# A change to a kernel

A Trainium2 kernel in raw Bass. Each change is traced through the code before it is run; then its result is given, and at the end why.

## The inputs

From the reference program:

~~~python
D_MODEL = 1024
BATCH = 1
SEQ = 128
DEPTH = 2
DEC_BATCH = 1
DEC_SEQ = 512
PAST_LEN = 128
GRID_W = 64
ROPE_BASE = 10000.0
EPS = 1e-6
Q_BLOCK = 128
DA_HEADS = 4
DA_DH = 64
DA_OUT = DA_HEADS * 2 * DA_DH
MLA_HEADS = 8
MLA_Q_RANK = 256
MLA_KV_RANK = 128
MLA_NOPE = 64
MLA_ROPE = 32
MLA_V = 64
MLA_OUT = MLA_HEADS * MLA_V
SWA_HEADS = 8
SWA_KV_HEADS = 2
SWA_DH = 64
WINDOW = 128
W_BLOCK = 128
SWA_OUT = SWA_HEADS * SWA_DH
IN_SIZES = (DA_OUT, DA_OUT, DA_OUT, MLA_Q_RANK, MLA_KV_RANK, MLA_ROPE,
            SWA_HEADS * SWA_DH, SWA_KV_HEADS * SWA_DH, SWA_KV_HEADS * SWA_DH)
IN_COLS = 3 * DA_OUT + MLA_Q_RANK + MLA_KV_RANK + MLA_ROPE + SWA_HEADS * SWA_DH + 2 * SWA_KV_HEADS * SWA_DH
N_EXPERTS = 16
EXPERT_FF = 1024
CAPACITY_FACTOR = 2
kernel_name = 'hybrid_flow_prefix_diffmla_swa_ec'
~~~

The reference program's inputs, by name, type and shape:

~~~text
x_prompt: float32 [1, 128, 1024]
x_sample: float32 [1, 512, 1024]
cache_da_k: float32 [1, 2, 128, 4, 128]
cache_da_v: float32 [1, 2, 128, 4, 128]
cache_mla_ckv: float32 [1, 2, 128, 128]
cache_mla_krope: float32 [1, 2, 128, 32]
cache_swa_k: float32 [1, 2, 128, 2, 64]
cache_swa_v: float32 [1, 2, 128, 2, 64]
c: float32 [1, 1024]
c_ctx: float32 [1024]
w_ada: float32 [2, 1024, 6144]
b_ada: float32 [2, 6144]
norm1: float32 [2, 1024]
norm2: float32 [2, 1024]
w_in: float32 [2, 1024, 2720]
da_lq1: float32 [2, 64]
da_lk1: float32 [2, 64]
da_lq2: float32 [2, 64]
da_lk2: float32 [2, 64]
da_subln: float32 [2, 128]
mla_q_norm: float32 [2, 256]
mla_w_qb: float32 [2, 256, 768]
mla_kv_norm: float32 [2, 128]
mla_w_kvb: float32 [2, 128, 1024]
swa_sink: float32 [2, 8]
w_gate: float32 [2, 1024, 3072]
w_br_da: float32 [2, 512, 1024]
w_br_mla: float32 [2, 512, 1024]
w_br_swa: float32 [2, 512, 1024]
w_o: float32 [2, 1024, 1024]
w_router: float32 [2, 1024, 16]
w_ff1: float32 [2, 16, 1024, 1024]
w_ff3: float32 [2, 16, 1024, 1024]
w_ff2: float32 [2, 16, 1024, 1024]
final_norm: float32 [1024]
~~~

## The kernel

This version passes the check below. Parts that the changes do not touch are left out, as marked.

~~~python
import math
from contextlib import ExitStack
import numpy as np
import concourse.bass as bass
from concourse import mybir
FP32 = mybir.dt.float32
FP32R = mybir.dt.float32r
ALU = mybir.AluOpType
ACT = mybir.ActivationFunctionType
AX = mybir.AxisListType
P = 128
D = 1024
KT = D // P
DEPTH = 2
NLAT, NPR, NCTX = 512, 128, 128
T = NLAT + NPR
# ... lines 17 to 19 left out
KEYS = NLAT + NCTX + NPR
KEY_TILES = KEYS // P
# ... lines 22 to 24 left out
DA_H, DH = 4, 64
QR, KVR, MROPE, MNOPE, MV, MH = 256, 128, 32, 64, 64, 8
MQ = MNOPE + MROPE
SW_H, SW_KV = 8, 2
BR = 512
IN_COLS = 3 * BR + QR + KVR + MROPE + SW_H * DH + 2 * SW_KV * DH
MLA_AT = 3 * BR
SWQ_AT = MLA_AT + QR + KVR + MROPE
SWK_AT = SWQ_AT + SW_H * DH
SWV_AT = SWK_AT + SW_KV * DH
NE, FF = 16, 1024
CAP_L, CAP_P = 2 * NLAT // NE, 2 * NPR // NE
CAP = CAP_L + CAP_P
PAIRS = NE // 2
SLOTS_P = NE * CAP_P
NEG = -1.0e30
# ... lines 41 to 46 stand in the diff
        out[name] = (at, at + width)
        at += width
    return out, at
CONST, CONST_COLS = _layout([
    ("ident", P), ("swap", P), ("swap32", MROPE), ("ones", P), ("mask", 4 * P),
# ... lines 52 to 55 left out
def shape_constants():
# ... lines 57 to 66 left out
    put("swap32", slice(MNOPE, MQ), swap[:MROPE, :MROPE])
    put("ones", slice(0, P), 1.0)
    before = np.where(p[None, :] >= p[:, None], 0.0, NEG)
    after = np.where(p[None, :] <= p[:, None], 0.0, NEG)
# ... lines 71 to 81 left out
    a64 = angles(DH)
    a64 = np.concatenate([a64, a64])
    a32 = angles(MROPE)
    put("cos64", slice(0, P), np.cos(a64))
    put("sin64", slice(0, P), np.sin(a64))
    put("cos32", slice(MNOPE, MQ), np.cos(a32))
    put("sin32", slice(MNOPE, MQ), np.sin(a32))
# ... lines 89 to 95 left out
def chunk_plan():
    loads, frees, at = [], [], {}
    blocks = iter(range(len(ADA)))
    def block(l, kind, c0, width=512):
        loads.append((l, kind, 0, c0, width))
        loads.append((l, kind, HALF, c0, width))
        return [len(loads) - 2, len(loads) - 1]
    def dense(l, name, kind, c0, width=512):
        at[l, name] = len(loads)
        frees.extend(block(l, kind, c0, width))
# ... lines 106 to 117 left out
    for l in range(DEPTH):
# ... lines 119 to 121 left out
        for name, b in (("da_v", 2), ("da_q", 0), ("da_k", 1)):
            dense(l, name, "in", b * BR)
        gates(l, 0, "br_da")
        dense(l, "mla_in", "in", MLA_AT, QR + KVR + MROPE)
        dense(l, "sw_q", "in", SWQ_AT)
        for kind, width in (("qb", MH * MQ), ("kvb", MH * (MNOPE + MV))):
# ... lines 128 to 131 left out
        dense(l, "sw_kv", "in", SWK_AT, 2 * SW_KV * DH)
# ... lines 133 to 140 left out
    for n in range(len(loads)):
        s = n if n < RING else slots[frees[n - RING]]
# ... lines 143 to 148 left out
CHUNKS, AT, SLOT, USE = chunk_plan()
assert PAIR_CHUNKS % RING == 0
# ... lines 151 to 162 left out
MM, _mm_dense = _turns([
    ("norm1", 1), ("da_v", TT), ("da_q", 4), ("da_k_rot", 12), ("da_s", 2 * DA_N),
    ("da_out", 16), ("mla_in", 10), ("kr_rot", 1), ("mla_v", KEY_TILES),
# ... lines 166 to 182 left out
SW_Q = [MM["mla_in"] + n for n in (4, 6, 8, 9)]
MLA_NORM = [MM["mla_in"] + n for n in (5, 7)]
# ... lines 185 to 188 left out
H_TILES, H_AT = [], {}
def _h_tiles(name, turns, chunks, cols):
    H_AT[name] = len(H_TILES)
    for t_, c_, (c0, width) in zip(turns, chunks, cols):
        H_TILES.append((t_, c_, c0, width))
_four = [(m * P, P) for m in range(4)]
def _gate_chunks(g):
    return [("gate", g, m // 4) for m in range(KT)]
_h_tiles("da_q", [MM["da_q"] + m for m in range(4)], [("da_q",)] * 4, _four)
_h_tiles("da_k", DA_K, [("da_k",)] * 4, _four)
_h_tiles("da_gate", [MM["da_out"] + 2 * m for m in range(KT)], _gate_chunks(0), _four * 2)
_h_tiles("mla_in", [MM["mla_in"] + m for m in range(4)], [("mla_in",)] * 4, _four[:3] + [(3 * P - MNOPE, MQ)])
_h_tiles("sw_q", SW_Q, [("sw_q",)] * 4, _four)
_h_tiles("mla_gate", [MM["mla_out"] + 2 * m for m in range(KT)], _gate_chunks(1), _four * 2)
_h_tiles("sw_kv", [SW_K, SW_V], [("sw_kv",)] * 2, _four[:2])
_h_tiles("sw_gate", [MM["sw_out"] + 2 * m for m in range(KT)], _gate_chunks(2), _four * 2)
H_N = len(H_TILES)
def h_tile(l, q):
    turn, place, c0, width = H_TILES[q]
    return turn, AT[(l, *place)] if len(place) > 1 else AT[l, place[0]], c0, width
# ... lines 209 to 211 left out
UK = HALF // UNITS
# ... lines 213 to 251 left out
def build(nc, a):
    ctx = ExitStack()
    with ctx:
# ... lines 255 to 262 left out
        def rounded(name, host, at, shape):
            return nc.alloc_sbuf_tensor_at(name, shape, FP32R, offset=place[host] + 4 * at)
# ... lines 265 to 270 left out
        ring = [sb(f"ring{i}", [P, HALF, 512]) for i in range(RING)]
        x = sb("x", [P, KT, T])
        h = sb("h", [P, KT, T])
        merged = sb("merged", [P, KT, T])
        tok = merged[:, :, :].rearrange("p k t -> p (k t)").rearrange("p (t c) -> p t c", c=D)
# ... lines 276 to 284 stand in the diff
        const = sb("const", [P, CONST_COLS])
        rows = sb("rows", [NROWS, P])
        cols = sb("cols", [P, NROWS])
        mod = sb("mod", [P, 48, 2])
# ... lines 289 to 292 left out
        bc = sb("bc", [P, 4 * DH + SW_H + 2])
# ... lines 294 to 317 left out
        da_q, da_k = view(0, 4, T), view(2560, 4, KEYS)
# ... lines 319 to 324 left out
        cq, ckv = view(0, 2, T), view(1280, KEYS)
        ml_v = view(2048, KEY_TILES, 512)
        ml_q = [view(5120 + i * T, T) for i in range(2)]
        ml_k = [view(6400 + i * KEYS, KEYS) for i in range(2)]
        ml_o = view(7936, 4, T)
        ml_p = [view(at, T) for at in (10496, 11136, 14912)]
        sw_q, sw_kraw = view(12288, 4, T), view(2560, KEYS)
        sw_k = view(3328, 2, KEYS)
        sw_v = view(4864, KEY_TILES, SW_KV * DH)
        sw_vraw = view(6656, T)
# ... lines 335 to 337 left out
        w_lo = [rounded(f"w_lo{i}", "scratch", 2048 + i * UK * 512, [P, UK, 512]) for i in range(SPLITS)]
        w_hi = [rounded(f"w_hi{i}", "h", i * UK * 512, [P, UK, 512]) for i in range(SPLITS)]
        x_hi = [rounded("xa_hi", "scratch", 6144, [P, KT, CAP]), rounded("xb_hi", "scratch", 7424, [P, KT, P])]
        x_lo = [rounded("xa_lo", "scratch", 6784, [P, KT, CAP]), rounded("xb_lo", "scratch", 8448, [P, KT, P])]
        hid = view(9472, FF)
        hid_hi = [rounded("hida_hi", "h", 2 * CHUNK, [P, KT, P]), rounded("hidb_hi", "merged", 3 * D, [P, KT, P])]
        hid_lo = [rounded("hida_lo", "scratch", 10496, [P, KT, P]), rounded("hidb_lo", "merged", 4 * D, [P, KT, P])]
        ye_hi = rounded("ye_hi", "scratch", 11520, [P, D])
        ye_lo = rounded("ye_lo", "pt", 0, [P, D])
# ... lines 347 to 349 left out
        hot_t = rounded("hot_t", "scratch", 14592, [P, NLAT])
# ... lines 351 to 363 left out
        mm = [ctx.enter_context(nc.psum_tensor(f"mm{i}", [P, 1024], FP32)) for i in range(2)]
        tp = ctx.enter_context(nc.psum_tensor("tp", [P, 1024], FP32))
        oo = [ctx.enter_context(nc.psum_tensor(f"oo{i}", [P, 512], FP32)) for i in range(2)]
        slot_in = [sem(f"slot{i}_in") for i in range(RING)]
        chunks_free = sem("chunks_free")
        mm_full = [sem(f"mm{i}_full") for i in range(2)]
        mm_empty = [sem(f"mm{i}_empty") for i in range(2)]
# ... lines 371 to 397 left out
        h_hi_ready, h_lo_ready = sem("h_hi_ready"), sem("h_lo_ready")
# ... lines 399 to 423 left out
        def wait_mm_empty(eng, l, j, e=None):
            eng.wait_ge(mm_empty[j % 2], mm_count(l, j, e))
        def wait_mm_read(eng, l, j, e=None):
            eng.wait_ge(mm_empty[j % 2], mm_count(l, j, e) + 1)
# ... lines 428 to 448 left out
            before, after = [t - 1] * (t > 0), [t + 1] * (t < LT - 1)
            return before + [t, LT] + after, 0 if before else P
        def sw_slot(u, what, m=0, n=1):
            lo = 10 * (u % 4) + 2 * ("max", "neg", "sum", "sink", "weight").index(what) + m
# ... lines 453 to 458 stand in the diff
        def pair_part(l, e, m):
            return l * LAYER_UNITS + e * PAIR_UNITS + (m + 1)
        def pair_used(l, e, p):
# ... lines 462 to 464 left out
        def ada_plan(l, g):
            begin, copied, turned, kept = [[[] for _ in range(KT)] for _ in range(4)]
            for mb in range(2):
                for i, n in enumerate(gate_blocks(l, g, mb)):
                    for step, table in enumerate((begin, copied, turned, kept)):
# ... lines 470 to 473 left out
        def _(sp):
# ... lines 475 to 477 left out
            def chunk_source(l, kind, k0, c0, width):
# ... lines 479 to 485 left out
                return a[w][l, r0:r0 + HALF * P, c0:c0 + width].rearrange("(k p) c -> p k c", p=P)
            def chunk_target(kind, to, width):
                if kind == "qb":
                    return to[:, :, :].rearrange("p k c -> p (k c)")[:, 0:2 * MH * MQ].rearrange(
                        "p (k c) -> p k c", k=2)
                if kind == "kvb":
                    return to[:, :, :].rearrange("p k c -> p (k c)")[:, 0:MH * (MNOPE + MV)]
                return to[:, :, 0:width]
            for l in range(DEPTH):
# ... lines 495 to 503 left out
                for i, key in enumerate(("da_lq1", "da_lk1", "da_lq2", "da_lk2")):
                    sp.dma_start(bc[:, i * DH:(i + 1) * DH], a[key][l].partition_broadcast(P)).then_inc(small_in, 16)
                sp.dma_start(bc[:, 4 * DH:4 * DH + SW_H], a["swa_sink"][l].partition_broadcast(P)).then_inc(small_in, 16)
                sp.dma_start(bc[:, 4 * DH + SW_H:], a["lam"][l].partition_broadcast(P)).then_inc(small_in, 16)
# ... lines 508 to 511 left out
                def load(i):
                    of, kind, k0, c0, width = CHUNKS[i]
                    sp.wait_ge(chunks_free, i + 1)
                    sp.dma_start(chunk_target(kind, chunk(i), width),
                                 chunk_source(of, kind, k0, c0, width)).then_inc(slot_in[SLOT[i]], 16)
                first = AT["ada", 0] if l == 0 else AT[l, "da_v"]
                for i in range(first, first + RING):
# ... lines 519 to 522 left out
                sp.dma_start(ctx_in[:, KVR + MNOPE:KVR + MQ], a["cache_mla_krope"][0, l]).then_inc(ctx_kin, 16)
# ... lines 524 to 526 left out
                for i in range(first + RING, AT[l, "da_q"]):
# ... lines 528 to 530 left out
                for i in range(max(first + RING, AT[l, "da_q"]), AT[l, "sw_kv"]):
# ... lines 532 to 538 left out
                for n, tiles in enumerate((slice(0, 2), slice(2, KT))):
                    sp.dma_start(x[:, tiles, :], a["x_spill"][:, tiles, :]).then_inc(x_back[n], 16)
                load(AT[l, "pairs"] - 1)
                with sp.Fori(0, PAIRS) as e:
# ... lines 543 to 545 left out
                    for half, blocks in ((0, hidden), (1, hidden), (0, out), (1, out)):
                        for w, c0 in blocks:
                            for k0 in (0, HALF):
                                sp.wait_ge(chunks_free, e * PAIR_CHUNKS + (i + 1))
                                sp.dma_start(chunk(i)[:, :, :],
                                             a[w][l, 2 * e + half, k0 * P:(k0 + HALF) * P, c0:c0 + 512]
                                             .rearrange("(k p) c -> p k c", p=P)).then_inc(slot_in[SLOT[i]], 16)
# ... lines 553 to 560 left out
        def _(pool):
            pool.sem_inc(chunks_free, RING)
# ... lines 563 to 566 left out
            for l in range(DEPTH):
# ... lines 568 to 597 left out
                consumed(MM["mla_in"] + 3, 2)
# ... lines 599 to 610 left out
                for u in range(SW_PAIRS):
                    width = len(sw_tiles(u // SW_P)[0]) * P
                    pool.wait_ge(sw_weight, l * SW_PAIRS + u + 1)
                    for m in range(2):
                        last = pool.tensor_scalar(sw_p[u % 3][m][:, 0:width], sw_p[u % 3][m][:, 0:width],
                                                  sw_slot(u, "weight", m), 1.0, ALU.mult, ALU.mult)
# ... lines 617 to 640 left out
        def _(pe):
# ... lines 642 to 656 left out
            def norm_of_x(l, turn, n):
                pe.wait_ge(sum_ready, n)
                wait_mm_empty(pe, l, turn)
                for lo, hi in ((0, 512), (512, T)):
                    last = pe.matmul(mm[turn % 2][:, lo:hi], ones, tmp[2][:, lo:hi], start=True, stop=True)
                last.then_inc(mm_full[turn % 2], 1)
            def norm_sum(l, turn, sq0, used0, tiles):
                wait_mm_empty(pe, l, turn)
                for k in range(tiles):
                    pe.wait_ge(sq_ready, l * PER_LAYER["sq_ready"] + (sq0 + k + 1))
                    for lo, hi in ((0, 512), (512, T)):
                        last = pe.matmul(mm[turn % 2][:, lo:hi], ones, tmp[k % 2][:, lo:hi],
# ... lines 669 to 673 left out
            def weight(i, k, c0, c1):
                return chunk(i + k // HALF)[:, k % HALF, c0:c1]
            def ada_begin(n):
                if n >= 2:
                    pe.wait_ge(ada_done, n - 1)
                for half in range(2):
                    i = AT["ada", n] + half
                    wait_chunk(pe, i)
                    for kk in range(HALF):
                        last = pe.matmul(oo[n % 2][32 * kk:32 * (kk + 1), 0:512], c_t[:, half * HALF + kk, :],
                                         chunk(i)[:, kk, :], start=(half == 0), stop=(half == 1),
                                         tile_position=(0, 32 * kk))
                last.then_inc(ada_full, 1)
            def ada_turn(n):
                pe.wait_ge(ada_read, n + 1)
                for m in range(4):
                    last = pe.matmul(oo[n % 2][:, 2 * m:2 * m + 2], ada_sum[:, m * P:(m + 1) * P], c_("parts"),
                                     start=(m == 0), stop=(m == 3), skip_group_check=True)
# ... lines 692 to 698 stand in the diff
                    pe.wait_ge(dw_ready, l * 2 * H_N + (u + 1))
                    for kk in range(HALF):
# ... lines 701 to 711 stand in the diff
                for m in range(KT):
                    c = AT[l, "gate", g, m // 4]
                    if m % 4 == 0:
# ... lines 715 to 721 left out
                    product(mm[(j + 1) % 2], lambda k: weight(c + 2, k, m0, m0 + P), lambda k: o_t[:, k, :], 4)\
# ... lines 723 to 727 left out
            def values(l, c, turn, c0, width, before):
                for t in range(TT):
                    j = turn + t
                    wait_mm_empty(pe, l, j)
                    for k in range(KT):
                        if t == 0:
                            before(k)
                        last = pe.matmul(mm[j % 2][:, 0:width], h[:, k, t * P:(t + 1) * P],
                                         weight(c, k, c0, c0 + width), start=(k == 0), stop=(k == KT - 1))
# ... lines 737 to 743 left out
            def latent_keys(t):
                return [(0, 512, 0), (512, T, 512)] if t < LT else [(T, KEYS, 0)]
# ... lines 746 to 753 left out
            for l in range(DEPTH):
# ... lines 755 to 777 left out
                def da_rotate(m):
                    src = da_q[:, m, 0:NLAT] if m < 4 else da_k[:, m - 4, 0:NLAT]
                    j = DA_ROT[m]
                    wait_mm_read(pe, l, MM["da_q"] + m if m < 4 else DA_K[m - 4])
# ... lines 782 to 785 left out
                for m in range(4):
                    da_rotate(m)
                    product_h(l, H_AT["da_k"] + m)
# ... lines 789 to 791 left out
                for m in range(4):
                    last = pe.transpose(tp[:, m * P:(m + 1) * P], da_k[:, m, T:KEYS], ident)
# ... lines 794 to 799 left out
                def da_score(i):
# ... lines 801 to 805 left out
                    for lo, hi, at in pieces:
                        for m in range(2):
                            r = slice(m * DH, (m + 1) * DH)
# ... lines 809 to 844 left out
                pe.transpose(tp[0:MQ, P:2 * P], ctx_in[:, KVR:KVR + MQ], ident).then_inc(t_full, 1)
                wait_chunks(l, AT[l, "mla_in"], 2)
                for m in range(4):
                    product_h(l, H_AT["mla_in"] + m)
                wait_chunks(l, AT[l, "sw_q"], 2)
# ... lines 850 to 856 left out
                wait_mm_read(pe, l, MM["mla_in"] + 3)
# ... lines 858 to 872 left out
                def project_head(hd, piece):
# ... lines 874 to 877 left out
                    if piece == 0:
                        product(mm[j % 2][0:MQ, :], lambda k: wqb[:, k, hd * MQ:(hd + 1) * MQ],
                                lambda k: cq[:, k, :], 2).then_inc(mm_full[j % 2], 1)
# ... lines 881 to 885 left out
                    else:
                        pe.matmul(mm[j % 2][MNOPE:MQ, 0:NLAT], c_("swap32", slice(MNOPE, MQ)),
                                  ml_q[hd % 2][MNOPE:MQ, 0:NLAT], start=True, stop=True).then_inc(mm_full[j % 2], 1)
# ... lines 889 to 892 left out
                pe.transpose(tp[:, P:P + MROPE], ml_k[0][MNOPE:MQ, T:KEYS],
                             ident[MNOPE:MQ, MNOPE:MQ]).then_inc(t_full, 1)
# ... lines 895 to 960 left out
                pe.transpose(tp[:, 0:P], sw_kraw[:, T:KEYS], ident).then_inc(t_full, 1)
# ... lines 962 to 1112 left out
                def job(q, e, last_pair, before=None):
# ... lines 1114 to 1119 left out
                    for c in range(JOB_UNITS):
# ... lines 1121 to 1126 left out
                        for kk in range(UK):
                            k = (c % (2 * UNITS)) * UK + kk
                            for i, (a_, b_) in enumerate(((hi, w_lo), (lo, w_hi), (hi, w_hi))):
                                last = pe.matmul(out[0:rows_, bank:bank + 512], a_[:, k, 0:rows_],
                                                 b_[n % SPLITS][:, kk, :], start=(k == 0 and i == 0),
# ... lines 1132 to 1175 left out
        def _(act):
            def copy(out, in_, scale=1.0):
                return act.activation(out, in_, ACT.Copy, scale=scale)
            def squares(l, tiles, sq0, used0, src):
                for k in range(tiles):
                    if k >= 2:
                        act.wait_ge(sq_used, l * PER_LAYER["sq_used"] + (used0 + k - 1))
                    act.activation(tmp[k % 2][:, :], src(k), ACT.Square).then_inc(sq_ready, 1)
            def squares_of_x(l, sq0, used0, tile_ready):
                for k in range(KT):
# ... lines 1186 to 1188 left out
                    act.activation(tmp[k % 2 if k else 2][:, :], x[:, k, :], ACT.Square).then_inc(sq_ready, 1)
            def first_rstd(l, n):
                act.wait_ge(var_ready, l * PER_LAYER["var_ready"] + (n + 1))
                act.activation(rstd[:, :], tmp[2][:, :], ACT.Ln)
                act.drain()
                act.activation(rstd[:, :], rstd[:, :], ACT.Exp, scale=-0.5).then_inc(r0_ready, 1)
# ... lines 1195 to 1200 left out
            def hi_of_tile(l, q):
                _, c, c0, width = h_tile(l, q)
                for half in range(2):
# ... lines 1204 to 1210 left out
                    copy(dw_hi[u % 2][:, :, 0:width], chunk(c + half)[:, :, c0:c0 + width]).then_inc(dw_hi_ready, 1)
# ... lines 1212 to 1216 left out
            def gates(l, g, turn, turned, q0):
                _, copied, _, _ = ada_plan(l, g)
                for m in range(KT):
                    j = turn + 2 * m
                    for n in copied[m]:
                        ada_copy(n)
                    if q0 + m + 1 < H_N:
                        hi_of_tile(l, q0 + m + 1)
# ... lines 1225 to 1231 stand in the diff
                act.wait_ge(nm_ready, l * NM_LAYER + (i + 1))
                wait_mm_full(act, l, j)
                act.activation(out, mm[j % 2][:, 0:width], ACT.Exp, bias=stat[:, sum_at:sum_at + 1],
                               accum_out=stat[:, sum_at + 16:sum_at + 17])
            for l in range(DEPTH):
                act.wait_ge(cols_ready, l + 1)
                if l == 0:
                    lo, hi = ROWS["c"][0], ROWS["c_ctx"][1]
                    act.activation(silu_t[:, :], cols[:, lo:hi], ACT.Exp, scale=-1.0).then_inc(silu_e, 1)
                act.wait_ge(lam_e, l + 1)
                act.activation(lam[:, 2:4], lam[:, 0:2], ACT.Exp).then_inc(lam_e_done, 1)
# ... lines 1243 to 1252 left out
                wait_t_full(act, l, TR["da_ctx"])
                copy(da_k[:, :, NLAT:T], tp[:, 0:512].rearrange("p (m t) -> p m t", m=4)).then_inc(t_empty, 1)
                hi_of_tile(l, 0)
# ... lines 1256 to 1262 stand in the diff
                    copy(da_v[:, t if t < LT else PRT + 1, :], mm[j % 2][:, 0:512]).then_inc(mm_empty[j % 2], 1)
                for m in range(4):
# ... lines 1265 to 1278 stand in the diff
                copy(new_out[:, :], tp[:, 0:512]).then_inc(t_empty, 1)
                wait_t_read(act, l, TR["da_new"])
                act.dma_start(a["new_da_k"][0, l].rearrange("t h d -> t (h d)"), new_out[:, :]).then_inc(new_sent, 16)
# ... lines 1282 to 1284 left out
                def turn_out_da(t):
                    wait_t_full(act, l, TR["da"] + DA_TO[t])
                    copy(da_q[:, :, t * P:(t + 1) * P], tp[:, 0:512].rearrange("p (m t) -> p m t", m=4),
                         lam[:, 7:8]).then_inc(t_empty, 1)
                def da_exps(i):
                    maps, _ = da_maps(i)
                    for m in range(2):
                        wait_mm_read(act, l, MM["da_s"] + 2 * i + m)
                        act.activation(maps[m], maps[m], ACT.Exp, bias=da_slot(i, "neg", m), scale=-1.0,
# ... lines 1294 to 1306 left out
                act.activation(da_r0, da_r0, ACT.Exp, scale=-0.5).then_inc(rs_done, 1)
# ... lines 1308 to 1310 left out
                wait_t_full(act, l, TR["mla_ctx"])
                copy(ckv[:, NLAT:T], tp[:, 0:P])
                copy(ml_k[0][MNOPE:MQ, NLAT:T], tp[MNOPE:MQ, P:2 * P]).then_inc(t_empty, 1)
                for m in range(2):
# ... lines 1315 to 1331 stand in the diff
                    j = SW_Q[m]
# ... lines 1333 to 1339 stand in the diff
                act.activation(tmp[0][:, 0:NLAT], ckv[:, 0:NLAT], ACT.Square)
                act.activation(tmp[0][:, NLAT:T], ckv[:, T:KEYS], ACT.Square).then_inc(sq_ready, 1)
                sw_q_in(1)
                first_rstd(l, 2)
                sw_q_in(2)
                sw_q_in(3)
                for t in range(KEY_TILES):
                    j = MM["mla_v"] + t
                    wait_mm_full(act, l, j)
                    copy(ml_v[:, t, :], mm[j % 2][:, 0:512]).then_inc(mm_empty[j % 2], 1)
                wait_t_full(act, l, TR["mla_new"])
                act.wait_ge(new_sent, l * NEW_STORES * 16 + 16)
                copy(new_out[:, 0:P + MROPE], tp[:, 0:P + MROPE]).then_inc(t_empty, 1)
                wait_t_read(act, l, TR["mla_new"])
                act.dma_start(a["new_mla_ckv"][0, l], new_out[:, 0:P]).then_inc(new_sent, 16)
                act.dma_start(a["new_mla_krope"][0, l], new_out[:, P:P + MROPE]).then_inc(new_sent, 16)
                def head_in(hd, piece):
                    j = mla_prep(hd, piece)
                    wait_mm_full(act, l, j)
                    if piece == 0:
                        copy(ml_q[hd % 2][0:MQ, :], mm[j % 2][0:MQ, 0:T], MQ ** -0.5).then_inc(mm_empty[j % 2], 1)
                    else:
                        copy(ml_k[hd % 2][0:MNOPE, :], mm[j % 2][0:MNOPE, 0:KEYS]).then_inc(mm_empty[j % 2], 1)
# ... lines 1363 to 1368 left out
                for s in range(MLA_N + 2):
                    if s < MLA_N:
# ... lines 1371 to 1377 left out
                        act.sem_inc(mm_empty[j % 2], 1)
# ... lines 1379 to 1382 left out
                gates(l, 1, MM["mla_out"], lambda: None, H_AT["mla_gate"])
                act.wait_ge(merged_ready, l * 3 + 2)
                wait_t_full(act, l, TR["sw_ctx"])
                copy(sw_kraw[:, NLAT:T], tp[:, 0:P]).then_inc(t_empty, 1)
# ... lines 1387 to 1397 stand in the diff
                wait_t_read(act, l, TR["sw_vt"])
                act.dma_start(a["new_swa_v"][0, l].rearrange("t h d -> t (h d)"), sw_v[:, PRT + 1, :]).then_inc(v_sent, 16)
                wait_t_full(act, l, TR["sw_new"])
                act.wait_ge(new_sent, l * NEW_STORES * 16 + 48)
# ... lines 1402 to 1404 left out
                def sw_exps(u):
                    width = len(sw_tiles(u // SW_P)[0]) * P
                    j = MM["sw_s"] + u
                    for m in range(2):
                        act.wait_ge(nm_ready, l * NM_LAYER + (MLA_N + 2 * u + m + 1))
                        act.activation(sw_p[u % 3][m][:, 0:width], mm[j % 2][:, m * 512:m * 512 + width], ACT.Exp,
                                       bias=sw_slot(u, "neg", m), accum_out=sw_slot(u, "sum", m))
                    act.wait_ge(sw_sink_in, l * SW_PAIRS + u + 1)
                    act.activation(sw_slot(u, "sink", 0, 2), sw_slot(u, "sink", 0, 2), ACT.Exp)
                    act.drain()
                    act.sem_inc(mm_empty[j % 2], 1)
# ... lines 1416 to 1433 left out
                act.activation(aff[:, :, :], aff[:, :, :], ACT.Exp).then_inc(lg_e, 1)
# ... lines 1435 to 1440 left out
                for g in range(2):
                    j = MM["gather_p"] + g
                    wait_mm_full(act, l, j)
                    copy(xe_p[:, 4 * g:4 * g + 4, :],
                         mm[j % 2][:, :].rearrange("p (k s) -> p k s", k=4)).then_inc(mm_empty[j % 2], 1)
                wait_t_full(act, l, TR["hot_p"])
                copy(hotw_pt.rearrange("p g s -> p (g s)"), tp[:, 0:2 * P]).then_inc(t_empty, 1)
                def hi_of_chunk(n, e, last_pair=False):
                    i = AT[l, "pairs"] + n
                    for u in range(UNITS):
# ... lines 1451 to 1459 left out
                        copy(w_hi[m % SPLITS][:, :, :], chunk(i)[:, u * UK:(u + 1) * UK, :])\
# ... lines 1461 to 1471 left out
                def silu(q, e, last_pair):
# ... lines 1473 to 1475 left out
                    act.activation(tmp[q % 2][0:rows_, 0:512], mm[j % 2][0:rows_, 0:512], ACT.Silu)\
# ... lines 1477 to 1542 left out
        def _(dve):
            def tt(out, in0, in1, op):
                return dve.tensor_tensor(out, in0, in1, op)
# ... lines 1546 to 1552 left out
            def refine_rstd(l, turn, n, width):
                wait_mm_full(dve, l, turn)
                ts(tmp[2][:, :], mm[turn % 2][:, 0:T], 1.0 / width, ALU.mult, EPS, ALU.add).then_inc(var_ready, 1)
                dve.drain()
                dve.sem_inc(mm_empty[turn % 2], 1)
                dve.wait_ge(r0_ready, l * PER_LAYER["r0_ready"] + (n + 1))
                tt(tmp[2][:, :], tmp[2][:, :], rstd[:, :], ALU.mult)
                dve.drain()
                tt(tmp[2][:, :], tmp[2][:, :], rstd[:, :], ALU.mult)
                dve.drain()
                ts(tmp[2][:, :], tmp[2][:, :], -0.5, ALU.mult, 1.5, ALU.add)
                dve.drain()
                tt(rstd[:, :], rstd[:, :], tmp[2][:, :], ALU.mult)
                dve.drain()
            def add_squares(l, k, sq0):
                dve.wait_ge(sq_ready, l * PER_LAYER["sq_ready"] + (sq0 + k + 1))
                tt(tmp[2][:, :], tmp[2][:, :], tmp[k % 2][:, :], ALU.add).then_inc(sq_used, 1)
# ... lines 1570 to 1578 left out
            def rope(l, j, dst, rows_, cos, sin, t_):
                wait_mm_full(dve, l, j)
                tt(t_[rows_, 0:NLAT], mm[j % 2][rows_, 0:NLAT], sin, ALU.mult).then_inc(mm_empty[j % 2], 1)
                tt(dst, dst, cos, ALU.mult)
                dve.drain()
                return tt(dst, dst, t_[rows_, 0:NLAT], ALU.add)
            def lo_of_tile(l, q):
                _, c, c0, width = h_tile(l, q)
# ... lines 1587 to 1593 stand in the diff
                row = (ROWS["b_next"] if ADA[n][0] > 0 and b < ADA_FIRST else ROWS["b_ada"])[0] + 4 * b
                dve.wait_ge(ada_turned, n + 1)
                tt(mod[:, 4 * b:4 * b + 4, :], oo[n % 2][:, 0:8].rearrange("p (m g) -> p m g", g=2),
                   cols[:, row:row + 4].unsqueeze(2).to_broadcast([P, 4, 2]), ALU.add).then_inc(ada_done, 1)
# ... lines 1598 to 1602 left out
            def merge(l, g, turn, first, q0):
                _, _, _, kept = ada_plan(l, g)
                for m in range(KT):
                    t_ = tmp[m % 2]
# ... lines 1607 to 1617 left out
                    if first:
                        tt(merged[:, m, :], mm[j % 2][:, 0:T], t_[:, :], ALU.mult)
                    else:
                        tt(t_[:, :], mm[j % 2][:, 0:T], t_[:, :], ALU.mult)
                        dve.drain()
                        tt(merged[:, m, :], merged[:, m, :], t_[:, :], ALU.add)
                    dve.drain()
                    dve.sem_inc(mm_empty[j % 2], 1)
# ... lines 1626 to 1640 left out
            for l in range(DEPTH):
# ... lines 1642 to 1646 left out
                if l == 0:
# ... lines 1648 to 1653 left out
                    for g, name in enumerate(("c", "c_ctx")):
                        lo, hi = ROWS[name]
                        last = tt(c_t[:, :, g], silu_t[:, g * KT:(g + 1) * KT], cols[:, lo:hi], ALU.mult)
                    last.then_inc(silu_ready, 1)
                tt(bc[:, 0:DH], bc[:, 0:DH], bc[:, DH:2 * DH], ALU.mult)
                tt(bc[:, 2 * DH:3 * DH], bc[:, 2 * DH:3 * DH], bc[:, 3 * DH:4 * DH], ALU.mult)
                dve.drain()
                dve.tensor_reduce(lam[:, 0:2], bc[:, 0:4 * DH].rearrange("p (g d) -> p g d", g=2)[:, :, 0:DH],
                                  AX.X, ALU.add).then_inc(lam_e, 1)
                dve.wait_ge(lam_e_done, l + 1)
                tt(lam[:, 4:5], lam[:, 3:4], lam[:, 2:3], ALU.subtract)
                dve.drain()
                tt(lam[:, 5:6], lam[:, 4:5], bc[:, 4 * DH + SW_H:4 * DH + SW_H + 1], ALU.subtract)
                tt(lam[:, 7:8], col("subln"), bc[:, 4 * DH + SW_H + 1:4 * DH + SW_H + 2], ALU.mult)
# ... lines 1668 to 1677 left out
                make_gain(0, "norm1")
                scale_h(0)
                dve.wait_ge(x_spilled, l * 16 + 16)
                lo_of_tile(l, 0)
# ... lines 1682 to 1688 stand in the diff
                for m in range(8):
                    dst = da_q[:, m, 0:NLAT] if m < 4 else da_k[:, m - 4, 0:NLAT]
                    last = rope(l, DA_ROT[m], dst, slice(0, P), c_("cos64"), c_("sin64"), tmp[m % 2])
                    if m < 3:
                        lo_of_tile(l, H_AT["da_k"] + m + 1)
                last.then_inc(da_roped, 1)
                def da_maxima(i):
                    maps, width = da_maps(i)
                    zero = const[:, CONST["mask"][0] + P:CONST["mask"][0] + P + 1].to_broadcast([P, width])
                    for m in range(2):
# ... lines 1699 to 1704 left out
                        dve.tensor_tensor_reduce(out=maps[m], in0=mm[j % 2][:, 0:width], in1=zero, op0=ALU.add,
                                                 op1=ALU.min, scale=-1.0, scalar=-NEG, accum_out=da_slot(i, "neg", m))
                        dve.drain()
                        dve.sem_inc(mm_empty[j % 2], 1)
# ... lines 1709 to 1722 left out
                def da_sum(t):
                    dve.wait_ge(da_squared, l * TT + t + 1)
                    dve.tensor_reduce(da_ss[:, DA_H * t:DA_H * (t + 1)],
                                      tmp[t % 2][:, 0:512].rearrange("p (h d) -> p h d", h=DA_H), AX.X, ALU.add)
# ... lines 1727 to 1741 left out
                tt(da_ss, da_ss, da_r0, ALU.mult)
                dve.drain()
                tt(da_ss, da_ss, da_r0, ALU.mult)
# ... lines 1745 to 1747 left out
                tt(da_r0, da_r0, da_ss, ALU.mult)
                dve.drain()
                for t in range(TT):
                    o_ = da_o[:, t, :].rearrange("p (h d) -> p h d", h=DA_H)
                    r_ = da_r0[:, t * DA_H:(t + 1) * DA_H]
                    tt(o_, o_, r_.unsqueeze(2).to_broadcast([P, DA_H, P]), ALU.mult).then_inc(o_ready, 1)
                merge(l, 0, MM["da_out"], True, H_AT["da_gate"])
                for q in range(1, 6):
                    lo_of_tile(l, H_AT["mla_in"] + q)
                refine_rstd(l, MLA_NORM[0], 1, QR)
                for m in range(2):
                    last = stt(cq[:, m, :], cq[:, m, :], col("q_norm", m), rstd[:, :], ALU.mult, ALU.mult)
                last.then_inc(c_normed, 1)
                dve.drain()
                lo_of_tile(l, H_AT["sw_q"] + 2)
                refine_rstd(l, MLA_NORM[1], 2, KVR)
                lo_of_tile(l, H_AT["sw_q"] + 3)
                stt(ckv[:, 0:NLAT], ckv[:, 0:NLAT], col("kv_norm"), rstd[:, 0:NLAT], ALU.mult, ALU.mult)
                stt(ckv[:, T:KEYS], ckv[:, T:KEYS], col("kv_norm"), rstd[:, NLAT:T], ALU.mult, ALU.mult)\
                    .then_inc(c_normed, 1)
                r32 = slice(MNOPE, MQ)
                wait_t_read(dve, l, TR["mla_ctx"])
                rope(l, MM["kr_rot"], ml_k[0][r32, 0:NLAT], r32, c_("cos32", r32), c_("sin32", r32),
                     tmp[MM["kr_rot"] % 2])
                dve.drain()
                dve.tensor_copy(ml_k[1][r32, :], ml_k[0][r32, :]).then_inc(kr_ready, 1)
                def rope_head(hd, part):
                    j = mla_prep(hd, 2)
                    t_, q_ = tmp[j % 2][r32, 0:NLAT], ml_q[hd % 2][r32, 0:NLAT]
                    if part == 0:
                        wait_mm_full(dve, l, j)
                        tt(t_, mm[j % 2][r32, 0:NLAT], c_("sin32", r32), ALU.mult).then_inc(mm_empty[j % 2], 1)
                    else:
                        tt(q_, q_, c_("cos32", r32), ALU.mult)
                        dve.drain()
                        tt(q_, q_, t_, ALU.add).then_inc(mq_roped, 1)
# ... lines 1784 to 1833 left out
                def sw_maxima(u):
# ... lines 1835 to 1840 left out
                    for m in range(2):
                        s_ = mm[j % 2][:, m * 512:m * 512 + width]
                        dve.tensor_tensor_reduce(out=s_, in0=s_, in1=const[:, lo:lo + width], op0=ALU.add, op1=ALU.max,
                                                 scale=1.0, scalar=NEG, accum_out=sw_slot(u, "max", m))
# ... lines 1845 to 1851 left out
                def sw_weights(u):
# ... lines 1853 to 1855 left out
                    dve.reciprocal(sw_slot(u, "weight", 0, 2), sw_slot(u, "weight", 0, 2)).then_inc(sw_weight, 1)
# ... lines 1857 to 1860 left out
                def sw_keep(u):
# ... lines 1862 to 1864 left out
                    dve.tensor_copy(sw_q[:, p, t * P:(t + 1) * P], oo[o % 2][:, 0:P]).then_inc(o_empty[o % 2], 1)
# ... lines 1866 to 1878 left out
                for m in range(KT):
# ... lines 1880 to 1886 left out
                    last.then_inc(mm_empty[j % 2], 1)
# ... lines 1888 to 1899 left out
                dve.tensor_copy(lgt_e[e16, :], mm[j % 2][e16, 0:T]).then_inc(mm_empty[j % 2], 1)
# ... lines 1901 to 1967 left out
                def outputs(q, e, last_pair):
# ... lines 1969 to 1972 left out
                    stt(ye_lo[rows_, :], mm[j % 2][rows_, :], aff_slot[rows_, :], f(ye_hi[rows_, :]),
                        ALU.mult, ALU.subtract).then_inc(mm_empty[j % 2], 1)
# ... lines 1975 to 1977 left out
                def lo_of_chunk(n, e, before=None):
                    i = AT[l, "pairs"] + n
                    for u in range(UNITS):
# ... lines 1981 to 1984 left out
                        tt(w_lo[m % SPLITS][:, :, :], chunk(i)[:, u * UK:(u + 1) * UK, :],
                           f(w_hi[m % SPLITS][:, :, :]), ALU.subtract).then_inc(w_ready, 1)
# ... lines 1987 to 2002 left out
                def hidden(q, e, last_pair):
# ... lines 2004 to 2007 left out
                    tt(hid[0:rows_, n * 512:(n + 1) * 512], mm[j % 2][0:rows_, 512:1024], tmp[n][0:rows_, 0:512],
                       ALU.mult).then_inc(mm_empty[j % 2], 1)
                    dve.drain()
                    dve.sem_inc(hid_ready, 1)
                def lo_of_hidden(q, e):
# ... lines 2013 to 2015 left out
                    tt(hid_lo[q // 2][:, 4 * n:4 * n + 4, 0:rows_],
                       tp[:, 0:512].rearrange("p (k s) -> p k s", k=4)[:, :, 0:rows_],
                       f(hid_hi[q // 2][:, 4 * n:4 * n + 4, 0:rows_]), ALU.subtract).then_inc(t_empty, 1)
# ... lines 2019 to 2114 left out
~~~

## The check

Each version is built for the chip and then run in the instruction-level simulator with its race detector on. The run must end, and the outputs must be finite and agree with the reference within bounds. A version can fail by a data race, a semaphore race, a deadlock, NaN or inf, wrong values, a read of memory that it has not written, or a refusal by the build. The simulator fills memory that was never written with NaN and refuses most reads of bytes that still belong to an earlier tile.

## Change 1, to the kernel above

~~~diff
--- before.py
+++ after.py
@@ -41,6 +41,8 @@
 RING = 6
 HALF = 4
 CHUNK = HALF * 512
+H_AT0 = 192
+HALVES = ((0, T // 2), (T // 2, T))
 def _layout(parts):
     at, out = 0, {}
     for name, width in parts:
@@ -276,9 +278,9 @@
         SCRATCH = 15872
         scratch = sb("scratch", [P, SCRATCH])
         pt = sb("pt", [P, 2, T])
-        h_hi = rounded("h_hi", "x", 0, [P, KT, NLAT])
+        h_hi = rounded("h_hi", "x", 0, [P, KT, T])
         h_lo = rounded("h_lo", "h", 0, [P, KT, T])
-        dw_lo = [rounded(f"dw_lo{i}", "x", KT * NLAT + i * HALF * P, [P, HALF, P]) for i in range(2)]
+        ring_lo = [rounded(f"ring_lo{i}", f"ring{i}", 0, [P, HALF, 512]) for i in range(RING)]
         dw_hi = [rounded(f"dw_hi{i}", "pt", i * HALF * P, [P, HALF, P]) for i in range(2)]
         tmp = [sb(f"tmp{i}", [P, T]) for i in range(3)]
         rstd = tmp_r = sb("rstd", [P, T])
@@ -453,6 +455,10 @@
             return stat[:, lo:lo + n]
         def chunk(i):
             return ring[SLOT[i]]
+        def chunk_lo(i):
+            return ring_lo[SLOT[i]]
+        def h_out(j):
+            return mm[j % 2][:, H_AT0:H_AT0 + T]
         def wait_chunk(eng, i, e=None):
             n = USE[i] if e is None else USE[i] + e * (PAIR_CHUNKS // RING)
             eng.wait_ge(slot_in[SLOT[i]], 16 * n)
@@ -692,7 +698,7 @@
                 last.then_inc(ada_turned, 1)
             def product_h(l, q, before=None):
                 j, c, c0, width = h_tile(l, q)
-                out = mm[j % 2]
+                out = h_out(j)
                 wait_mm_empty(pe, l, j)
                 for half in range(2):
                     u = 2 * q + half
@@ -701,11 +707,11 @@
                         k = half * HALF + kk
                         if before is not None:
                             before(k)
-                        for i, (w_, h_) in enumerate(((dw_lo, h_hi), (dw_hi, h_lo), (dw_hi, h_hi))):
-                            pe.matmul(out[0:width, 0:NLAT], w_[u % 2][:, kk, 0:width], h_[:, k, 0:NLAT],
-                                      start=(k == 0 and i == 0), stop=(k == KT - 1 and i == 2))
-                        last = pe.matmul(out[0:width, NLAT:T], weight(c, k, c0, c0 + width), h[:, k, NLAT:T],
-                                         start=(k == 0), stop=(k == KT - 1))
+                        w_hi_, w_lo_ = dw_hi[u % 2][:, kk, 0:width], chunk_lo(c + half)[:, kk, c0:c0 + width]
+                        for i, (w_, h_) in enumerate(((w_lo_, h_hi), (w_hi_, h_lo), (w_hi_, h_hi))):
+                            for lo, hi in HALVES:
+                                last = pe.matmul(out[0:width, lo:hi], w_, h_[:, k, lo:hi],
+                                                 start=(k == 0 and i == 0), stop=(k == KT - 1 and i == 2))
                     last.then_inc(mm_full[j % 2] if half else dw_used, 1)
             def branch_out(l, g, turn, o_t, turned, q0):
                 begin, _, ada_turns, _ = ada_plan(l, g)
@@ -1225,7 +1231,7 @@
                     wait_mm_full(act, l, j)
                     if m >= 2:
                         wait_mm_read(act, l, j - 3)
-                    act.activation(tmp[m % 2][:, :], mm[j % 2][:, 0:T], ACT.Exp, scale=-1.0).then_inc(mm_empty[j % 2], 1)
+                    act.activation(tmp[m % 2][:, :], h_out(j), ACT.Exp, scale=-1.0).then_inc(mm_empty[j % 2], 1)
                     if m == 0:
                         turned()
             def exps(l, i, j, out, width, sum_at):
@@ -1256,7 +1262,7 @@
                 act.drain()
                 act.wait_ge(x_spilled, l * 16 + 16)
                 for k in range(KT):
-                    copy(h_hi[:, k, :], h[:, k, 0:NLAT]).then_inc(h_hi_ready, 1)
+                    copy(h_hi[:, k, :], h[:, k, :]).then_inc(h_hi_ready, 1)
                 for t in range(TT):
                     j = MM["da_v"] + t
                     wait_mm_full(act, l, j)
@@ -1265,14 +1271,14 @@
                     j = MM["da_q"] + m
                     hi_of_tile(l, m + 1)
                     wait_mm_full(act, l, j)
-                    copy(da_q[:, m, :], mm[j % 2][:, 0:T], DH ** -0.5).then_inc(mm_empty[j % 2], 1)
+                    copy(da_q[:, m, :], h_out(j), DH ** -0.5).then_inc(mm_empty[j % 2], 1)
                 for m in range(4):
                     j = DA_K[m]
                     if m < 3:
                         hi_of_tile(l, 4 + m + 1)
                     wait_mm_full(act, l, j)
-                    copy(da_k[:, m, 0:NLAT], mm[j % 2][:, 0:NLAT])
-                    copy(da_k[:, m, T:KEYS], mm[j % 2][:, NLAT:T]).then_inc(mm_empty[j % 2], 1)
+                    copy(da_k[:, m, 0:NLAT], h_out(j)[:, 0:NLAT])
+                    copy(da_k[:, m, T:KEYS], h_out(j)[:, NLAT:T]).then_inc(mm_empty[j % 2], 1)
                 wait_mm_read(act, l, MM["da_v"] + TT - 1)
                 act.dma_start(a["new_da_v"][0, l].rearrange("t h d -> t (h d)"), da_v[:, PRT + 1, :]).then_inc(v_sent, 16)
                 wait_t_full(act, l, TR["da_new"])
@@ -1315,17 +1321,17 @@
                     j = MM["mla_in"] + m
                     hi_of_tile(l, H_AT["mla_in"] + m + 1)
                     wait_mm_full(act, l, j)
-                    copy(cq[:, m, :], mm[j % 2][:, 0:T]).then_inc(mm_empty[j % 2], 1)
+                    copy(cq[:, m, :], h_out(j)).then_inc(mm_empty[j % 2], 1)
                 j = MM["mla_in"] + 2
                 hi_of_tile(l, H_AT["mla_in"] + 3)
                 wait_mm_full(act, l, j)
-                copy(ckv[:, 0:NLAT], mm[j % 2][:, 0:NLAT])
-                copy(ckv[:, T:KEYS], mm[j % 2][:, NLAT:T]).then_inc(mm_empty[j % 2], 1)
+                copy(ckv[:, 0:NLAT], h_out(j)[:, 0:NLAT])
+                copy(ckv[:, T:KEYS], h_out(j)[:, NLAT:T]).then_inc(mm_empty[j % 2], 1)
                 j = MM["mla_in"] + 3
                 hi_of_tile(l, H_AT["sw_q"])
                 wait_mm_full(act, l, j)
-                copy(ml_k[0][MNOPE:MQ, 0:NLAT], mm[j % 2][MNOPE:MQ, 0:NLAT])
-                copy(ml_k[0][MNOPE:MQ, T:KEYS], mm[j % 2][MNOPE:MQ, NLAT:T]).then_inc(mm_empty[j % 2], 1)
+                copy(ml_k[0][MNOPE:MQ, 0:NLAT], h_out(j)[MNOPE:MQ, 0:NLAT])
+                copy(ml_k[0][MNOPE:MQ, T:KEYS], h_out(j)[MNOPE:MQ, NLAT:T]).then_inc(mm_empty[j % 2], 1)
                 act.drain()
                 squares(l, 2, KT, KT - 1, lambda k: cq[:, k, :])
                 def sw_q_in(m):
@@ -1333,7 +1339,7 @@
                     if m < 3:
                         hi_of_tile(l, H_AT["sw_q"] + m + 1)
                     wait_mm_full(act, l, j)
-                    copy(sw_q[:, m, :], mm[j % 2][:, 0:T], DH ** -0.5).then_inc(mm_empty[j % 2], 1)
+                    copy(sw_q[:, m, :], h_out(j), DH ** -0.5).then_inc(mm_empty[j % 2], 1)
                 sw_q_in(0)
                 first_rstd(l, 1)
                 act.wait_ge(c_normed, l * 2 + 1)
@@ -1387,11 +1393,11 @@
                 j = SW_K
                 hi_of_tile(l, H_AT["sw_kv"] + 1)
                 wait_mm_full(act, l, j)
-                copy(sw_kraw[:, 0:NLAT], mm[j % 2][:, 0:NLAT])
-                copy(sw_kraw[:, T:KEYS], mm[j % 2][:, NLAT:T]).then_inc(mm_empty[j % 2], 1)
+                copy(sw_kraw[:, 0:NLAT], h_out(j)[:, 0:NLAT])
+                copy(sw_kraw[:, T:KEYS], h_out(j)[:, NLAT:T]).then_inc(mm_empty[j % 2], 1)
                 j = SW_V
                 wait_mm_full(act, l, j)
-                copy(sw_vraw, mm[j % 2][:, 0:T]).then_inc(mm_empty[j % 2], 1)
+                copy(sw_vraw, h_out(j)).then_inc(mm_empty[j % 2], 1)
                 wait_t_full(act, l, TR["sw_vt"])
                 copy(sw_v[:, 0:LT, :], tp[:, 0:NLAT].rearrange("p (t c) -> p t c", c=P))
                 copy(sw_v[:, PRT + 1, :], tp[:, NLAT:T]).then_inc(t_empty, 1)
@@ -1587,7 +1593,7 @@
                 for half in range(2):
                     u = 2 * q + half
                     dve.wait_ge(dw_hi_ready, l * 2 * H_N + (u + 1))
-                    tt(dw_lo[u % 2][:, :, 0:width], chunk(c + half)[:, :, c0:c0 + width],
+                    tt(chunk_lo(c + half)[:, :, c0:c0 + width], chunk(c + half)[:, :, c0:c0 + width],
                        dw_hi[u % 2][:, :, 0:width].bitcast(FP32), ALU.subtract).then_inc(dw_ready, 1)
             def ada_keep(n):
                 b = ADA[n][1]
@@ -1682,7 +1688,7 @@
                 wait_mm_full(dve, l, MM["da_v"] + TT - 1)
                 for k in range(KT):
                     dve.wait_ge(h_hi_ready, l * KT + (k + 1))
-                    tt(h_lo[:, k, 0:NLAT], h[:, k, 0:NLAT], h_hi[:, k, :].bitcast(FP32), ALU.subtract)\
+                    tt(h_lo[:, k, :], h[:, k, :], h_hi[:, k, :].bitcast(FP32), ALU.subtract)\
                         .then_inc(h_lo_ready, 1)
                 for q in range(1, 5):
                     lo_of_tile(l, q)
~~~

### Trace

1. The hunks in order.
- Constants: `H_AT0 = 192`, `HALVES = ((0, 320), (320, 640))`, with T = 640.
- `h_hi` grows to [P, 8, 640] over `x`. `dw_lo` is removed. `ring_lo[i]` is added as an FP32R alias of `ring{i}` at offset 0.
- Helpers `chunk_lo(i)` and `h_out(j) = mm[j % 2][:, 192:832]`.
- `product_h` writes `h_out(j)`, three passes over two halves. The low weight comes from `chunk_lo`. The plain fp32 matmul on the prompt columns is removed.
- ScalarE readers in `gates`, da_q, da_k, mla_in, sw_q and sw_kv move to `h_out`. The `h_hi` copy covers 640 columns.
- `lo_of_tile` writes the low part in place into the ring slot. The `h_lo` subtraction covers 640 columns.

2. PSUM banks. `mm[i]` is [P, 1024] fp32, two banks of 512. Half one lands on columns 192 to 512, the first bank up to its edge. Half two lands on 512 to 832, the second bank. The Trainium skill, page "PSUM — Partial Sum Buffer", limits a matmul output to one bank and says a first matmul clears the written-bits of its whole bank. At k = 0, i = 0 both halves carry `start=True`, each in its own bank, so neither clears the other's group. Each matmul is 320 columns wide, under 512.

3. Readers. Do all readers of a `product_h` turn use the offset 192? da_q, da_k, cq, ckv, `ml_k[0]`, `sw_q`, `sw_kraw`, `sw_vraw` and the gate Exp all use `h_out(j)`. `h_out(j)[:, NLAT:T]` is columns 704 to 832, the prompt tokens. `merge` still reads `mm[j % 2][:, 0:T]`; the gate turn is `turn + 2 * m`, and the branch product goes by `product(mm[(j + 1) % 2], ...)`, which is unchanged. The line that sets `j` in `merge` is left out; the passing code multiplies the branch product by the gate in `t_`, so it reads the `product` output at offset 0.

4. Space and `h`. `h_hi` is 8 × 640 = 5120 elements, exactly `x`; before, 4096 + 2 × 512 = 5120 held `h_hi` and `dw_lo`. The copy follows `act.wait_ge(x_spilled, l * 16 + 16)`. `h_lo` now overwrites the prompt columns of `h` as well. The `values` matmuls of da_v read `h` before that, closed by `wait_mm_full(dve, l, MM["da_v"] + TT - 1)`. The other printed reader of `h[:, k, NLAT:T]` was the removed matmul. sw values come through `product_h` (SW_V), not `values`.

5. The in-place write. `lo_of_tile` stores W − hi over `chunk(c + half)[:, :, c0:c0 + width]`. It waits on `dw_hi_ready` at u + 1, so the ScalarE read of those columns is complete. PE waits on `dw_ready` at u + 1 before it reads them. For one tile the order holds. The raw weight is gone afterwards, so the next question is whether any later tile reads the same columns again.

6. Column ranges per chunk. `_four` gives (0,128), (128,128), (256,128), (384,128): disjoint. da_q, da_k and sw_q each use one pair of chunks with `_four`. Gates use `_four * 2` over chunk `m // 4`, disjoint inside each pair. sw_kv uses (0,128) and (128,128). mla_in uses `_four[:3] + [(3 * P - MNOPE, MQ)]`, so tile 3 is c0 = 384 − 64 = 320, width 96, columns 320 to 416. Tile 2 covers 256 to 384. Columns 320 to 384 belong to both, in the same chunks `AT[l, "mla_in"]` and `+ 1`.

7. Counters for l = 0. `H_AT["mla_in"]` = 4 + 4 + 8 = 16. Tile 2 is q = 18, u = 36 and 37. Tile 3 is q = 19, u = 38 and 39.
- DVE `lo_of_tile(18)`, u = 36: waits `dw_hi_ready >= 37`, writes columns 256 to 384 of chunk c, raises `dw_ready` to 37.
- ACT `hi_of_tile(19)`, u = 38: reads columns 320 to 416 of chunk c into `dw_hi[0]`.
- The waits of `hi_of_tile` are left out. `dw_hi[0]` was last read by PE at u = 36, so the passing code must hold this copy behind those matmuls, and they sit behind `dw_ready >= 37`. The ACT read therefore follows the DVE write: ordered, but it picks up low parts in columns 320 to 384.

8. Does that spoil values? Weight columns 320 to 384 of tile 3 give output partitions 0 to 63. The reader takes `h_out(j)[MNOPE:MQ, ...]`, partitions 64 to 96, from columns 384 to 416, which tile 2 never touched. The spoiled rows are finite and unread. This route leads to no wrong value.

9. The second write. DVE `lo_of_tile(19)`, u = 38, writes columns 320 to 416 of chunk c again. PE at u = 36 reads `chunk_lo(c)[:, kk, 256:384]`. Is the write behind that read? DVE waits `dw_hi_ready >= 39`, raised by the ACT copy at u = 38, which follows PE's u = 36 group by step 7 (`dw_used`). For half 1, u = 39 writes chunk c + 1 and PE reads it at u = 37, ending in `mm_full`. DVE waits `dw_hi_ready >= 40`, from the copy into `dw_hi[1]`, which PE also read at u = 37. In the passing code `lo_of_tile` had no wait of its own for reusing `dw_lo[u % 2]`, only `dw_hi_ready`, so this same chain guarded that buffer against PE's u − 2 reads. The chain also orders the earlier DVE write at u = 36 before the DVE read at u = 38.

10. Slot reuse. The DMA refill waits on `chunks_free`. The new DVE write precedes the PE matmuls of the same tile through `dw_ready`, and the slot is freed by `consumed(MM["mla_in"] + 3, 2)` and its like, tied to matmul turns. The body of `consumed` is left out. The refill already had to follow PE, ACT and DVE reads of the slot.

11. Operand legality. `ring_lo` needs `place["ring0"]` and so on; the ring is made by `sb(f"ring{i}", ...)`, like the hosts `x` and `h`, and the body of `sb` is left out. Bytes of the ring now go to FP32R matmuls under the name `ring_lo`, written under that name by DVE before each read (step 5). The `h`/`h_lo` pair is the same in-place form. The stationary operand is FP32R, [128, width], with a row step of 512 elements between `kk`; the moving operand is 320 wide. Later DMA writes go under the name `ring`. The Trainium skill does not say how the builder treats such an alias.

12. Semaphore counts. `dw_ready`, `dw_used`, `h_hi_ready`, `h_lo_ready` and `mm_full` keep their numbers. `last` is still the final matmul of each half, and the Trainium skill, page "TensorE: Matmul & The Clock Gate", says matmuls complete in program order. The prompt columns now use the same three-term split as the latent columns.

13. Weighing. No certain fault appears. The riskiest access is the rewrite of columns 320 to 384 of the mla_in chunks at u = 38 and 39 against PE's reads for tile 2; `dve.wait_ge(dw_hi_ready, l * 2 * H_N + (u + 1))` closes it through the reuse of `dw_hi`, and the spoiled rows go unread. A refusal of the alias or a race behind omitted waits remains possible. The forecast is a pass.

Verdict before the run: it passes the check (chance of passing: 72 in 100).

### Result

The version read memory that it had not written, or went out of bounds.

~~~text
RuntimeError: Attempt to read data for sbuf tensor ring3_52 (id: 10) accessed memory that's potentially conflicting with
  - ring_lo3_65 (line 266, 
~~~

## Trying a fix

The message, cut after "line 266,", says a read named `ring3` met bytes last written as `ring_lo3`; line 266 belongs to `ring_lo3`. Change 1 makes `lo_of_tile` store into `chunk_lo`. For mla_in, tile 2 covers columns 256 to 384 and tile 3, through `(3 * P - MNOPE, MQ)`, columns 320 to 416. After `lo_of_tile(18)`, `hi_of_tile(19)` reads columns 320 to 384 again through `chunk`, as steps 7 and 8 ordered but judged harmless. That this pair occupies slot 3 is likely; the slot list is left out. `lo_of_tile(19)` repeats the read. A repair must split each column once. Narrowing the tile itself would move its output off partitions 64 to 96, so both splits should skip the 64 lead columns. Other printed tiles sharing a chunk are disjoint.

~~~diff
--- before.py
+++ after.py
@@ -206,4 +206,6 @@
 _h_tiles("sw_gate", [MM["sw_out"] + 2 * m for m in range(KT)], _gate_chunks(2), _four * 2)
 H_N = len(H_TILES)
+def h_lead(q):
+    return MNOPE if q == H_AT["mla_in"] + 3 else 0
 def h_tile(l, q):
     turn, place, c0, width = H_TILES[q]
@@ -1215,5 +1217,6 @@
                             act.wait_ge(dw_used, l * H_N + q)
                     wait_chunk(act, c + half)
-                    copy(dw_hi[u % 2][:, :, 0:width], chunk(c + half)[:, :, c0:c0 + width]).then_inc(dw_hi_ready, 1)
+                    copy(dw_hi[u % 2][:, :, h_lead(q):width],
+                         chunk(c + half)[:, :, c0 + h_lead(q):c0 + width]).then_inc(dw_hi_ready, 1)
             def ada_copy(n):
                 act.wait_ge(ada_full, n + 1)
@@ -1594,6 +1597,7 @@
                     u = 2 * q + half
                     dve.wait_ge(dw_hi_ready, l * 2 * H_N + (u + 1))
-                    tt(chunk_lo(c + half)[:, :, c0:c0 + width], chunk(c + half)[:, :, c0:c0 + width],
-                       dw_hi[u % 2][:, :, 0:width].bitcast(FP32), ALU.subtract).then_inc(dw_ready, 1)
+                    tt(chunk_lo(c + half)[:, :, c0 + h_lead(q):c0 + width],
+                       chunk(c + half)[:, :, c0 + h_lead(q):c0 + width],
+                       dw_hi[u % 2][:, :, h_lead(q):width].bitcast(FP32), ALU.subtract).then_inc(dw_ready, 1)
             def ada_keep(n):
                 b = ADA[n][1]
~~~

Both splits of tile 3 now read only columns 384 to 416, still raw under the ring name. PE keeps its width of 96: lead columns of `dw_hi` hold tile 2's finite high parts, and `chunk_lo` holds tile 2's low parts, both behind earlier waits. They feed only output partitions 0 to 63, which no printed reader uses. Counts and space stay. Omitted readers of the ring or of `h` could hide a second fault, so a pass is likely, not sure. Chance of passing: 77 in 100.

The patched version passed the check.

The run confirms that the refusal is gone with both splits starting at `h_lead(q)`; neither split was tested alone, and the patched version was not run on a chip. It cures the fault by removing the reread, and keeps the in-place low part and the three passes. Tile 3's unread partitions 0 to 63 now mix two column ranges. "A repair must split each column once" is too strong: by the printed code, a separate low buffer for tile 2 would leave those ring columns raw for the second read; that was not run.

## Why change 1 failed

The rule comes from the check: most reads of bytes last written under another tensor are refused, even when the read is ordered after the write. In the passing kernel the same tiles overlapped, but the low part went to `dw_lo` and, in the printed lines, only the DMA wrote the ring. By the printed code the reread columns fed only unread output partitions, so the only objection shown is the simulator's.

The trace in hindsight. Steps 6 and 7 found the overlap and the read: "ordered, but it picks up low parts in columns 320 to 384". Step 8 tested it only for values and closed with "This route leads to no wrong value"; step 9 tested only ordering. Neither asked under which name those bytes were read.

Step 11 checked one direction, bytes "written under that name by DVE before each read", and skipped reads under `ring` after a `ring_lo` write. Its comparison, "The `h`/`h_lo` pair is the same in-place form", does not hold for these reads. In the printed passing code `h_lo` was written over columns `0:NLAT` after the da_v reads, and `product_h` read `h` only at `NLAT:T`. The write through `chunk_lo` and the read through `chunk`, set beside the columns of step 6 and the stated refusal rule, gave the failure.

The counts q = 18, 19 and u = 36 to 39 are right; step 13's "No certain fault appears" is false. Step 13 also weighed the wrong access as the riskiest, the rewrite against PE's reads. The patched version removes that rewrite of columns 320 to 384 too.

To carry over. When a change writes a result in place under an alias of its source buffer, list every later read under the source's name and check its range against the ranges already rewritten. For most reads, an overlap is refused by the simulator even when it is ordered and feeds only unread outputs, unless those bytes have first been written again under the source's name, as a refill does.
